# A change to a kernel

A Trainium2 kernel in Tile for eight cores. Each change is traced through the code before it is run; then its result is given, and at the end why.

## The inputs

From the reference program:

~~~python
D_MODEL = 1024
BATCH = 1
SEQ = 1024
DEPTH = 1
MIX_WIDTH = D_MODEL
ATT_WIDTH = MIX_WIDTH // 2
GMLP_WIDTH = MIX_WIDTH - ATT_WIDTH
ATT_HEAD_DIM = 64
N_ATT_HEADS = ATT_WIDTH // ATT_HEAD_DIM
N_GMLP_GROUPS = 8
GMLP_GROUP_DIM = GMLP_WIDTH // N_GMLP_GROUPS
CHUNK = 128
Q_BLOCK = 128
D_FF = 2816
CONV_WIDTH = 3
EPS = 1e-6
Q_END = ATT_WIDTH
K_END = 2 * ATT_WIDTH
V_END = 3 * ATT_WIDTH
U_END = V_END + GMLP_WIDTH
G_END = U_END + GMLP_WIDTH
IN_COLS = G_END + N_ATT_HEADS
kernel_name = "fox_gmlp_convffn_hybrid"
_drawn_inputs = setup_float32
def setup_float32(seed: int = 0) -> dict:
    key = jax.random.key(0)
    ks = jax.random.split(key, 16)
    f32 = jnp.float32
    x = jax.random.normal(ks[0], (BATCH, SEQ, D_MODEL), f32)
    norm_mix_g = 1.0 + 0.02 * jax.random.normal(ks[1], (DEPTH, D_MODEL), f32)
    w_in = jax.random.normal(ks[2], (DEPTH, D_MODEL, IN_COLS), f32) * D_MODEL ** -0.5
    b_forget = 2.0 + 0.5 * jax.random.normal(ks[3], (DEPTH, N_ATT_HEADS), f32)
    gmlp_norm_g = 1.0 + 0.02 * jax.random.normal(ks[4], (DEPTH, GMLP_WIDTH), f32)
    w_spatial = jax.random.normal(ks[5], (DEPTH, N_GMLP_GROUPS, CHUNK, CHUNK), f32) * CHUNK ** -0.5
    b_spatial = 1.0 + 0.1 * jax.random.normal(ks[6], (DEPTH, N_GMLP_GROUPS, CHUNK), f32)
    w_out = jax.random.normal(ks[7], (DEPTH, MIX_WIDTH, D_MODEL), f32) * MIX_WIDTH ** -0.5
    norm_ffn_g = 1.0 + 0.02 * jax.random.normal(ks[8], (DEPTH, D_MODEL), f32)
    w_up = jax.random.normal(ks[9], (DEPTH, D_MODEL, 2 * D_FF), f32) * D_MODEL ** -0.5
    conv_w = jax.random.normal(ks[10], (DEPTH, CONV_WIDTH, 2 * D_FF), f32) * CONV_WIDTH ** -0.5
    conv_b = 0.01 * jax.random.normal(ks[11], (DEPTH, 2 * D_FF), f32)
    w_down = jax.random.normal(ks[12], (DEPTH, D_FF, D_MODEL), f32) * D_FF ** -0.5
    norm_final_g = 1.0 + 0.02 * jax.random.normal(ks[13], (D_MODEL,), f32)
    return {"x": x, "norm_mix_g": norm_mix_g, "w_in": w_in, "b_forget": b_forget,
            "gmlp_norm_g": gmlp_norm_g, "w_spatial": w_spatial, "b_spatial": b_spatial,
            "w_out": w_out, "norm_ffn_g": norm_ffn_g, "w_up": w_up, "conv_w": conv_w,
            "conv_b": conv_b, "w_down": w_down, "norm_final_g": norm_final_g}
def setup_float32(seed=0):
    import zlib
    import numpy as np
    out = dict(_drawn_inputs(seed))
    spreads = {}
    factors = {'norm_mix_g': 3.543,
     'gmlp_norm_g': 8.0,
     'norm_ffn_g': 4.552,
     'conv_b': 22.153,
     'norm_final_g': 7.537}
    for name, (base, spread) in spreads.items():
        noise = np.random.default_rng([zlib.crc32(name.encode()), seed]).standard_normal(out[name].shape)
        drawn = base * np.exp(spread * noise) if base else spread * noise
        out[name] = __import__('jax').numpy.asarray(drawn.astype(out[name].dtype))
    for name, factor in factors.items():
        out[name] = (out[name] * factor).astype(out[name].dtype)
    return out
def setup_inputs():
    return {k: jnp.asarray(v).astype(jnp.bfloat16) for k, v in setup_float32(0).items()}
~~~

## The kernel

This version passes the check below.

~~~python
import concourse.bass as bass
from concourse import mybir
from concourse.libnrt import PhysicalAddress
from concourse.replica_groups import get_dma_mask_from_physical, logical_to_physical_core_id
from concourse.kernels.custom_comms.mesh import tile_mesh_allgather_device, tile_mesh_alltoall_device
AF = mybir.ActivationFunctionType
ALU = mybir.AluOpType
AX = mybir.AxisListType
BF = mybir.dt.bfloat16
F32 = mybir.dt.float32
G8 = [list(range(8))]
EPS = 1e-6
NEG = -1.0e30
def input_shard_spec():
    eight = ("core_a", "core_b", "hbm")
    return {
        "w_spatial": (None, eight, None, None),
        "b_spatial": (None, eight, None),
        "gmlp_norm_g": (None, eight),
        "b_forget": (None, eight),
    }
def kernel(tc, ins, outs):
    nc = tc.nc
    out = outs[0][0]
    x = ins["x"][0]
    w_in = ins["w_in"][0]
    w_out = ins["w_out"][0]
    w_up = ins["w_up"][0]
    w_down = ins["w_down"][0]
    E = mybir.EngineType
    with tc.sbuf_pool(name="sb", bufs=1) as sb, tc.sbuf_pool(name="wk", bufs=2) as wk, tc.psum_pool(
        name="pp", bufs=8
    ) as pp, tc.manual_schedule(engines={E.PE, E.Activation, E.DVE, E.SP}):
        TAGS = {"ps": 4, "nat": 3, "po": 1}
        def ps(dt=F32, shape=(128, 512), tag="ps"):
            return pp.tile(list(shape), dt, tag=tag, name=tag, bufs=TAGS[tag])
        identf = sb.tile([128, 128], F32, name="identf")
        ident = sb.tile([128, 128], BF, name="ident")
        triu = sb.tile([128, 128], F32, name="triu")
        onesf = sb.tile([128, 128], F32, name="onesf")
        onesb = sb.tile([1, 128], BF, name="onesb")
        maskq = sb.tile([128, 128], BF, name="maskq")
        pairs = sb.tile([128, 128], F32, name="pairs")
        quads = sb.tile([128, 128], F32, name="quads")
        epst = sb.tile([128, 1], F32, name="epst")
        zb = sb.tile([128, 512], BF, name="zb")
        w_in_sb = sb.tile([128, 8, 321], BF, name="w_in_sb", tag="early0")
        w_out_sb = sb.tile([128, 8, 1024], BF, name="w_out_sb")
        w_up_sb = sb.tile([128, 8, 704], BF, name="w_up_sb")
        w_dn_sb = [sb.tile([128, 3, 1024], BF, name=f"wd{r}") for r in range(6)] + [None, None]
        xt = sb.tile([128, 4, 1024], BF, name="xt", tag="early1")
        xr = [sb.tile([128, 512], BF, name=f"xr{h}") for h in range(2)]
        rows = sb.tile([17, 128], BF, name="rows")
        prow = sb.tile([1, 1024 + 65], BF, name="prow")
        cw = sb.tile([4, 704], BF, name="cw")
        wsp = sb.tile([128, 128], BF, name="wsp")
        gate = sb.tile([1, 8], BF, name="gate")
        nc.scalar.preload_act_table_set("natural_log_exp_and_others")
        nc.sync.dma_start(out=xt[:, 0, :], in_=x[0:128, :])
        nc.sync.dma_start(out=xt[:, 1, :], in_=x[128:256, :])
        nc.sync.dma_start(out=rows[0:8, :], in_=ins["norm_mix_g"][0].rearrange("(t p) -> t p", p=128))
        nc.sync.dma_start(out=xt[:, 2, :], in_=x[256:384, :])
        nc.sync.dma_start(out=rows[8:16, :], in_=ins["norm_ffn_g"][0].rearrange("(t p) -> t p", p=128))
        nc.sync.dma_start(out=rows[16:17, :], in_=ins["b_spatial"][0])
        nc.sync.dma_start(out=xt[:, 3, :], in_=x[384:512, :])
        pid = nc.sync.partition_id()
        nc.vector.memset(zb[:], 0.0)
        nc.vector.memset(identf[:], 0.0)
        nc.vector.memset(onesf[:], 1.0)
        nc.vector.memset(onesb[:], 1.0)
        nc.vector.memset(epst[:], EPS)
        nc.gpsimd.affine_select(out=identf[:], in_=identf[:], compare_op=ALU.not_equal, fill=1.0, base=0,
                                pattern=[[-1, 128]], channel_multiplier=1)
        nc.vector.tensor_copy(ident[:], identf[:])
        nc.gpsimd.affine_select(out=maskq[:], in_=zb[:, 0:128], compare_op=ALU.is_ge, fill=NEG, base=0,
                                pattern=[[-1, 128]], channel_multiplier=1)
        nc.gpsimd.affine_select(out=triu[:], in_=onesf[:], compare_op=ALU.is_ge, fill=0.0, base=0,
                                pattern=[[1, 128]], channel_multiplier=-1)
        for m, n in ((pairs, 64), (quads, 32)):
            for a in range(0, 128, n):
                nc.gpsimd.tensor_copy(m[a:a + n, :].rearrange("p (b f) -> p b f", f=n),
                                      identf[a:a + n, a:a + n].unsqueeze(1).to_broadcast([n, 128 // n, n]))
        def load_xr(h):
            for c in range(2):
                nc.sync.dma_start(out=xr[h][c * 64:(c + 1) * 64, :],
                                  in_=x[bass.ds(pid * 64 + h * 512, 64), c * 512:(c + 1) * 512])
        w_in_v = w_in.rearrange("(t p) c -> p t c", p=128)
        def load_w_in():
            nc.sync.dma_start(out=w_in_sb[:, :, 320:321], in_=w_in_v[:, :, bass.ds(pid + 2560, 1)])
            for dst, src in ((128, 1536), (192, 2048), (256, 1024), (0, 0), (64, 512)):
                nc.sync.dma_start(out=w_in_sb[:, :, dst:dst + 64], in_=w_in_v[:, :, bass.ds(pid * 64 + src, 64)])
        nc.gpsimd.dma_start(out=prow[:, 0:64], in_=ins["gmlp_norm_g"][:, :])
        nc.gpsimd.dma_start(out=prow[:, 64:65], in_=ins["b_forget"][:, :])
        nc.gpsimd.dma_start(out=wsp[:], in_=ins["w_spatial"][0, 0])
        nc.gpsimd.dma_start(out=prow[:, 65:65 + 1024], in_=ins["norm_final_g"][:].unsqueeze(0))
        def load_cw():
            for a in range(2):
                nc.sync.dma_start(out=cw[0:3, a * 352:(a + 1) * 352],
                                  in_=ins["conv_w"][0][:, bass.ds(pid * 352 + a * 2816, 352)])
                nc.sync.dma_start(out=cw[3:4, a * 352:(a + 1) * 352],
                                  in_=ins["conv_b"][0:1, bass.ds(pid * 352 + a * 2816, 352)])
        def load_w_out():
            for r in range(0, 8, 4):
                for a in range(2):
                    w_o = w_out[a * 512 + r * 64:a * 512 + r * 64 + 256, :].rearrange("(r p) n -> p r n", p=64)
                    nc.sync.dma_start(out=w_out_sb[a * 64:(a + 1) * 64, r:r + 4], in_=w_o)
        def load_w_up():
            w_up_v = w_up.rearrange("(t p) c -> p t c", p=128)
            for a in range(2):
                nc.sync.dma_start(out=w_up_sb[:, :, a * 352:(a + 1) * 352],
                                  in_=w_up_v[:, :, bass.ds(pid * 352 + a * 2816, 352)])
        def load_w_dn(r0, r1):
            for r in range(r0, r1):
                if r >= 6:
                    w_dn_sb[r] = sb.tile([128, 3, 1024], BF, name=f"wd{r}", tag=f"early{r - 6}")
                nc.sync.dma_start(out=w_dn_sb[r][:, 0:2, :],
                                  in_=w_down[r * 352:r * 352 + 256, :].rearrange("(t p) n -> p t n", p=128))
                nc.sync.dma_start(out=w_dn_sb[r][0:96, 2, :], in_=w_down[r * 352 + 256:r * 352 + 352, :])
        def hold(i, ap):
            nc.sync.dma_start(out=gate[:, i:i + 1], in_=ap)
        par = sb.tile([128, 17], F32, name="par")
        bc65 = sb.tile([128, 65], F32, name="bc65")
        wsT = sb.tile([128, 128], BF, name="wsT")
        def params0():
            p0 = ps()
            nc.tensor.matmul(p0[:, 0:17], lhsT=rows[:], rhs=ident[0:17, 0:17], start=True, stop=True)
            nc.vector.tensor_copy(par[:], p0[:, 0:17])
        def params1():
            p1 = ps()
            nc.tensor.matmul(p1[:, 0:65], lhsT=onesb[:], rhs=prow[:, 0:65], start=True, stop=True)
            nc.vector.tensor_copy(bc65[:], p1[:, 0:65])
            p2 = ps(BF, (128, 1024))
            nc.tensor.transpose(p2[:, 0:128], wsp[:], ident[:])
            nc.vector.tensor_tensor(wsT[:], p2[:, 0:128], triu[:], ALU.mult)
        qa = sb.tile([66, 1024], BF, name="qa")
        ka = sb.tile([66, 1024], BF, name="ka")
        vaug = sb.tile([128, 8, 65], BF, name="vaug")
        uv = sb.tile([128, 8, 128], BF, name="uv")
        z = sb.tile([128, 8], F32, name="z")
        nlf = sb.tile([128, 8], F32, name="nlf")
        pref = sb.tile([128, 9], F32, name="pref")
        chl = sb.tile([128, 8, 2], BF, name="chl")
        mixN = [sb.tile([128, 4, 128], BF, name=f"mixN{h}") for h in range(2)]
        mixT = [sb.tile([128, 512], BF, name=f"mixT{h}") for h in range(2)]
        mixr = [sb.tile([128, 8, 64], BF, name=f"mixr{h}") for h in range(2)]
        h2 = [sb.tile([128, 512], F32, name=f"h2_{h}") for h in range(2)]
        hs0 = [sb.tile([128, 512], BF, name=f"hs0_{h}") for h in range(2)]
        hs = [sb.tile([128, 512], BF, name=f"hsend{h}") for h in range(2)]
        xT = [sb.tile([128, 8, 512], BF, name=f"xT{h}", tag=f"xT{h}") for h in range(2)]
        hr = [sb.tile([128, 8, 512], BF, name=f"hrecv{h}") for h in range(2)]
        hc = sb.tile([128, 6, 2 + 1024], BF, name="hc")
        acts = [sb.tile([128, 3, 512], BF, name=f"acts{h}") for h in range(2)]
        actr = [sb.tile([128, 8, 3, 64], BF, name=f"actr{h}") for h in range(2)]
        osend = [sb.tile([128, 512], BF, name="os0"), sb.tile([128, 2, 256], BF, name="os1")]
        h2q = sb.tile([128, 2, 256], F32, name="h2q")
        gfinq = sb.tile([128, 256], F32, name="gfinq")
        cwT = sb.tile([128, 6, 4], F32, name="cwT")
        gfin = sb.tile([128, 512], F32, name="gfin")
        def fills():
            nc.vector.memset(pref[:, 0:1], 0.0)
            nc.gpsimd.memset(qa[64:66, :], 1.0)
            nc.gpsimd.memset(vaug[:, :, 64:65], 1.0)
            nc.gpsimd.memset(hc[:, :, 0:2], 0.0)
            for h in range(2):
                nc.gpsimd.memset(acts[h][96:128, 2, :], 0.0)
        def rsqrt_mean(dst, src, dim):
            nc.scalar.activation(dst, src, AF.Ln, scale=1.0 / dim, bias=epst[:])
            nc.scalar.activation(dst, dst, AF.Exp, scale=-0.5)
        def sumsq(src):
            junk = wk.tile([128, 512], BF, name="junk2", tag="junk2")
            s1 = wk.tile([128, 1], F32, name="s1", tag="s1")
            nc.scalar.activation(junk[:], src, AF.Square, accum_out=s1[:])
            return s1
        def row_rstd(s1, pr=None):
            p = ps(tag="nat")
            nc.tensor.matmul(p[:, 0:1], lhsT=(pairs if pr is None else pr)[:], rhs=s1[:], start=True, stop=True)
            s3 = wk.tile([128, 1], F32, name="s3", tag="s3")
            rsqrt_mean(s3[:], p[:, 0:1], 1024.0)
            return s3
        nts = {}
        def nt_hn(key, src, s3):
            nts[key] = wk.tile([128, 512], BF, name="hn", tag="hn")
            nc.vector.tensor_scalar(nts[key][:], src, s3[:], None, ALU.mult)
        def nt_tr(key):
            tp = ps(BF, (128, 4, 2, 64), "nat")
            for d in range(4):
                nc.tensor.transpose(tp[:, d], nts[key][:, d * 128:(d + 1) * 128], ident[:])
            nts[key] = tp
        def nt_ev(key, gain, dst):
            nc.vector.tensor_tensor(dst.rearrange("p (c d f) -> p d c f", c=2, d=4), nts[key][:],
                                    gain.rearrange("p (c d) -> p d c", c=2).unsqueeze(3).to_broadcast(
                                        [128, 4, 2, 64]), ALU.mult)
        def gather(dst, src):
            tile_mesh_allgather_device(tc, dst, src, "R p f -> S p R f", replica_groups=G8)
        xs = {}
        def x_sq(t):
            junk = wk.tile([128, 1024], BF, name="junk4", tag="ptT", bufs=3)
            s1 = wk.tile([128, 1], F32, name="s1x", tag="s1x", bufs=4)
            s3 = wk.tile([128, 1], F32, name="s3x", tag="s3x", bufs=4)
            nc.scalar.activation(junk[:], xt[:, t, :], AF.Square, accum_out=s1[:])
            rsqrt_mean(s3[:], s1[:], 1024.0)
            xs[t] = s3
        def x_hn(t):
            hn = wk.tile([128, 1024], BF, name="hn4", tag="pt", bufs=3)
            nc.vector.tensor_scalar(hn[:], xt[:, t, :], xs[t][:], None, ALU.mult)
            xs[t] = hn
        def x_tr(t):
            tp = ps(BF, (128, 8, 128))
            for k in range(8):
                nc.tensor.transpose(tp[:, k], xs[t][:, k * 128:(k + 1) * 128], ident[:])
            xs[t] = tp
        def x_ev(t):
            nc.vector.tensor_tensor(xT[0][:, :, t * 128:(t + 1) * 128], xs[t][:],
                                    par[:, 0:8].unsqueeze(2).to_broadcast([128, 8, 128]), ALU.mult)
        def stage0_send(h):
            nt_ev("x", par[:, 0:8], hs0[h][:])
            tile_mesh_allgather_device(tc, xT[h][:].rearrange("p k (r f) -> p k r f", r=8),
                                       hs0[h][:].rearrange("p (k f) -> p k f", k=8), "R p k f -> S p k R f",
                                       replica_groups=G8)
        def warm(n, src):
            p = ps()
            for i in range(n):
                nc.tensor.matmul(p[:], lhsT=zb[:, 0:128], rhs=src, start=(i == 0), stop=(i == n - 1))
        pns = {}
        def nat(h, t, k0=0, k1=8):
            if t % 2 == 0 and k0 == 0:
                pns[h, t // 2] = ps(F32, (128, 2, 193), "nat")
            pn = pns[h, t // 2]
            for kt in range(k0, k1):
                nc.tensor.matmul(pn[:, t % 2, :], lhsT=xT[h][:, kt, t * 128:(t + 1) * 128],
                                 rhs=w_in_sb[:, kt, 128:321], start=(kt == 0), stop=(kt == 7))
        def zadd(h, tt):
            T = 4 * h + 2 * tt
            nc.vector.tensor_scalar(z[:, T:T + 2], pns[h, tt][:, :, 192], bc65[:, 64:65], None, ALU.add)
        def vcopy(h):
            for tt in range(2):
                T = 4 * h + 2 * tt
                nc.vector.tensor_copy(vaug[:, T:T + 2, 0:64], pns[h, tt][:, :, 128:192])
        def gelu(h, tt):
            T = 4 * h + 2 * tt
            nc.scalar.activation(uv[:, T:T + 2, :], pns[h, tt][:, :, 0:128], AF.Gelu_apprx_tanh)
        def qk(h, k0, k1):
            if k0 == 0:
                pns[h, "q"] = ps()
            for kt in range(k0, k1):
                nc.tensor.matmul(pns[h, "q"][:], lhsT=w_in_sb[:, kt, 0:128], rhs=xT[h][:, kt, :],
                                 start=(kt == 0), stop=(kt == 7))
        def qk_out(h, i):
            cols = slice(h * 512, h * 512 + 512)
            pq = pns[h, "q"]
            if i == 0:
                nc.scalar.mul(qa[0:64, cols], pq[0:64, :], 0.125)
            else:
                nc.scalar.copy(ka[0:64, cols], pq[64:128, :])
        def forget1(h):
            t4 = slice(4 * h, 4 * h + 4)
            ab = wk.tile([128, 4], F32, name="ab", tag="ab")
            ex = wk.tile([128, 4], F32, name="ex", tag="ex")
            ln = wk.tile([128, 4], F32, name="ln", tag="ln")
            mn = wk.tile([128, 4], F32, name="mn", tag="mn")
            nc.vector.tensor_scalar(mn[:], z[:, t4], 0.0, None, ALU.min)
            nc.vector.scalar_tensor_tensor(ab[:], mn[:], 2.0, z[:, t4], ALU.mult, ALU.subtract)
            nc.scalar.activation(ex[:], ab[:], AF.Exp)
            nc.scalar.activation(ln[:], ex[:], AF.Ln, bias=1.0)
            pns[h, "f"] = (ln, mn)
        def forget2(h):
            t4 = slice(4 * h, 4 * h + 4)
            ln, mn = pns[h, "f"]
            nc.vector.tensor_tensor(nlf[:, t4], ln[:], mn[:], ALU.subtract)
            nc.vector.tensor_tensor_scan(pref[:, 4 * h + 1:4 * h + 5], onesf[:, 0:4], nlf[:, t4],
                                         pref[:, 4 * h:4 * h + 1], ALU.mult, ALU.add)
        def forget3(h):
            t4 = slice(4 * h, 4 * h + 4)
            pc = ps()
            nc.tensor.matmul(pc[:, 0:4], lhsT=triu[:], rhs=nlf[:, t4], start=True, stop=False)
            nc.tensor.matmul(pc[:, 0:4], lhsT=onesf[:], rhs=pref[:, t4], start=False, stop=True)
            nc.vector.tensor_copy(chl[:, t4, 0], pc[:, 0:4])
            nc.vector.tensor_tensor(chl[:, t4, 1], pc[:, 0:4], chl[:, t4, 0], ALU.subtract)
        def crow_mm(h):
            pr = ps()
            for t in range(4):
                nc.tensor.matmul(pr[64:66, t * 128:(t + 1) * 128], lhsT=chl[:, 4 * h + t, :], rhs=ident[:],
                                 start=True, stop=True)
            pns[h, "c"] = pr
        def crow_out(h):
            nc.vector.tensor_copy(ka[64:66, h * 512:h * 512 + 512], pns[h, "c"][64:66, :])
        vns = [None, None]
        def gmlp1a_v(h):
            t4 = slice(4 * h, 4 * h + 4)
            sq = wk.tile([128, 4, 64], F32, name="sq", tag="sq")
            nc.gpsimd.tensor_tensor(sq[:], uv[:, t4, 64:128], uv[:, t4, 64:128], ALU.mult)
            sg_ss = wk.tile([128, 4], F32, name="sg_ss", tag="sg_ss")
            nc.vector.reduce_sum(sg_ss[:], sq[:], axis=AX.X)
            pns[h, "ss"] = sg_ss
            vg = wk.tile([128, 4, 64], F32, name="vg", tag="vg")
            nc.gpsimd.tensor_tensor(vg[:], uv[:, t4, 64:128], bc65[:, 0:64].unsqueeze(1).to_broadcast([128, 4, 64]),
                                    ALU.mult)
            pns[h, "vg"] = vg
        def gmlp1a_s(h):
            rs = wk.tile([128, 4], F32, name="sg_rs", tag="sg_rs")
            rsqrt_mean(rs[:], pns[h, "ss"][:], 64.0)
            pns[h, "rs"] = rs
        def gmlp1b(h):
            vns[h] = wk.tile([128, 4, 64], BF, name="vn", tag="vn")
            nc.gpsimd.tensor_tensor(vns[h][:], pns[h, "vg"][:],
                                    pns[h, "rs"][:].unsqueeze(2).to_broadcast([128, 4, 64]), ALU.mult)
        def gmlp2(h):
            t4 = slice(4 * h, 4 * h + 4)
            pm = ps(F32, (128, 4, 64), "nat")
            nc.tensor.matmul(pm[:], lhsT=wsT[:], rhs=vns[h][:], start=True, stop=True)
            nc.vector.scalar_tensor_tensor(mixN[h][:, :, 64:128], pm[:], par[:, 16:17], uv[:, t4, 0:64], ALU.add,
                                           ALU.mult)
        pts, ptTs, pos = {}, {}, [None, None]
        def att_s(h, i):
            T = 4 * h + i
            parts = []
            for c in range(h + 1):
                w = 512 if c < h else (i + 1) * 128
                p = ps()
                nc.tensor.matmul(p[:, 0:w], lhsT=qa[:, T * 128:T * 128 + 128], rhs=ka[:, c * 512:c * 512 + w],
                                 start=True, stop=(c < h))
                if c == h:
                    nc.tensor.matmul(p[:, w - 128:w], lhsT=ident[:], rhs=maskq[:], start=False, stop=True)
                parts.append((p, c, w))
            pts[h, i] = parts
        def att_m(h, i):
            mx = wk.tile([128, 2], F32, name="mx", tag="mx", bufs=4)
            for p, c, w in pts[h, i]:
                nc.vector.reduce_max(mx[:, c:c + 1], p[:, 0:w], axis=AX.X, negate=True)
            if h:
                nc.vector.tensor_tensor(mx[:, 0:1], mx[:, 0:1], mx[:, 1:2], ALU.min)
            pts[h, i, "m"] = mx
        def att_e(h, i):
            pt = wk.tile([128, 1024], BF, name="pt", tag="pt", bufs=3)
            for p, c, w in pts[h, i]:
                nc.scalar.activation(pt[:, c * 512:c * 512 + w], p[:, 0:w], AF.Exp, bias=pts[h, i, "m"][:, 0:1])
            pts[h, i] = pt
        def att_t(h, i):
            n = 4 * h + i + 1
            tp = ps(BF, (128, 1024), "nat" if h else "ps")
            for j in range(n):
                nc.tensor.transpose(tp[:, j * 128:(j + 1) * 128], pts[h, i][:, j * 128:(j + 1) * 128], ident[:])
            pts[h, i] = tp
        def att_c(h, i):
            n = 4 * h + i + 1
            pT = wk.tile([128, 1024], BF, name="ptT", tag="ptT", bufs=3)
            if h and i < 1:
                nc.scalar.copy(pT[:, 0:n * 128], pts[h, i][:, 0:n * 128])
            else:
                nc.vector.tensor_copy(pT[:, 0:n * 128], pts[h, i][:, 0:n * 128])
            ptTs[h, i] = pT
        def att_v(h, i):
            n = 4 * h + i + 1
            if i == 0:
                pos[h] = ps(F32, (128, 4, 65), "po")
            for j in range(n):
                nc.tensor.matmul(pos[h][:, i, :], lhsT=ptTs[h, i][:, j * 128:(j + 1) * 128], rhs=vaug[:, j, :],
                                 start=(j == 0), stop=(j == n - 1))
        def finish_att(h):
            rec = wk.tile([128, 4], F32, name="rec", tag="rec")
            nc.vector.reciprocal(rec[:], pos[h][:, :, 64])
            nc.vector.tensor_tensor(mixN[h][:, :, 0:64], pos[h][:, :, 0:64],
                                    rec[:].unsqueeze(2).to_broadcast([128, 4, 64]), ALU.mult)
        def finish_mix(h):
            tp = ps(BF, (128, 4, 128))
            for t in range(4):
                nc.tensor.transpose(tp[:, t, :], mixN[h][:, t, :], ident[:])
            nc.vector.tensor_copy(mixT[h][:].rearrange("p (a b) -> p a b", a=4), tp[:])
        def exchange1(h):
            tile_mesh_alltoall_device(tc, mixr[h][:], mixT[h][:].rearrange("p (s f) -> p s f", s=8),
                                      "R p S f -> S p R f", replica_groups=G8)
        s1s, s3s = [None, None], [None, None]
        def stage3_mm(h, r0=0, r1=8):
            if r0 == 0:
                s1s[h] = ps()
            p = s1s[h]
            for r in range(r0, r1):
                for c in range(2):
                    nc.tensor.matmul(p[c * 64:(c + 1) * 64, :], lhsT=mixr[h][:, r, :],
                                     rhs=w_out_sb[:, r, c * 512:(c + 1) * 512], start=(r == 0), stop=(r == 7))
        def stage3_add(h):
            nc.vector.tensor_tensor(h2[h][:], s1s[h][:], xr[h][:], ALU.add)
            s1s[h] = sumsq(h2[h][:])
        def stage3_rs(h):
            s3s[h] = row_rstd(s1s[h])
        def stage3_hn(h):
            nt_hn(h, h2[h][:], s3s[h])
        def stage3_send(h):
            nt_ev(h, par[:, 8:16], hs[h][:])
            gather(hr[h][:], hs[h][:])
        def conv_params():
            pw = ps()
            for ct in range(6):
                n = 96 if ct % 3 == 2 else 128
                c0 = (ct // 3) * 352 + (ct % 3) * 128
                nc.tensor.matmul(pw[0:n, ct * 4:ct * 4 + 4], lhsT=cw[:, c0:c0 + n], rhs=ident[0:4, 0:4], start=True,
                                 stop=True)
            for a in range(2):
                nc.vector.tensor_copy(cwT[:, a * 3:a * 3 + 2, :].rearrange("p a b -> p (a b)"),
                                      pw[:, a * 12:a * 12 + 8])
                nc.vector.tensor_copy(cwT[0:96, a * 3 + 2, :], pw[0:96, a * 12 + 8:a * 12 + 12])
        def gain_params():
            pg = ps()
            for c in range(2):
                nc.tensor.matmul(pg[c * 64:(c + 1) * 64, :], lhsT=onesb[:, 0:64],
                                 rhs=prow[:, 65 + c * 512:65 + (c + 1) * 512], start=True, stop=True)
            nc.scalar.copy(gfin[:], pg[:])
            pg = ps()
            for c in range(4):
                nc.tensor.matmul(pg[c * 32:(c + 1) * 32, 0:256], lhsT=onesb[:, 0:32],
                                 rhs=prow[:, 65 + c * 256:65 + (c + 1) * 256], start=True, stop=True)
            nc.scalar.copy(gfinq[:], pg[:, 0:256])
        def split_h2():
            for q in range(2):
                for c in range(4):
                    nc.sync.dma_start(out=h2q[c * 32:(c + 1) * 32, q, :],
                                      in_=h2[1][(c // 2) * 64 + q * 32:(c // 2) * 64 + q * 32 + 32,
                                                (c % 2) * 256:(c % 2) * 256 + 256])
        ys = {}
        ups = {}
        def up_mm(h, ft, a, k0=0, k1=8):
            n = 96 if ft == 2 else 128
            c0 = a * 352 + ft * 128
            if k0 == 0:
                ups[h, ft, a] = ps()
            for kt in range(k0, k1):
                nc.tensor.matmul(ups[h, ft, a][0:n, :], lhsT=w_up_sb[:, kt, c0:c0 + n],
                                 rhs=hr[h][:, :, kt * 64:(kt + 1) * 64], start=(kt == 0), stop=(kt == 7))
        def up_post(h, ft, a):
            b = 2 + h * 512
            n = 96 if ft == 2 else 128
            ct = a * 3 + ft
            p = ups[h, ft, a]
            nc.scalar.copy(hc[0:n, ct, b:b + 512], p[0:n, :])
            y0 = wk.tile([128, 512], BF, name="y0", tag="y0")
            y1 = wk.tile([128, 512], BF, name="y1", tag="y1")
            y2 = wk.tile([128, 512], BF, name="y2", tag="y2")
            nc.scalar.activation(y0[0:n], p[0:n, :], AF.Identity, scale=cwT[0:n, ct, 2:3], bias=cwT[0:n, ct, 3:4])
            nc.vector.scalar_tensor_tensor(y1[0:n], hc[0:n, ct, b - 1:b + 511], cwT[0:n, ct, 1:2], y0[0:n],
                                           ALU.mult, ALU.add)
            nc.vector.scalar_tensor_tensor(y2[0:n], hc[0:n, ct, b - 2:b + 510], cwT[0:n, ct, 0:1], y1[0:n],
                                           ALU.mult, ALU.add)
            ys[a] = y2
        def up(h, ft, a):
            up_mm(h, ft, a)
            up_post(h, ft, a)
        def glu(h, ft):
            n = 96 if ft == 2 else 128
            sl = wk.tile([128, 512], BF, name="sl", tag="sl")
            nc.scalar.activation(sl[0:n], ys[1][0:n], AF.Silu)
            nc.vector.tensor_tensor(acts[h][0:n, ft, :], sl[0:n], ys[0][0:n], ALU.mult)
        def stage4(h):
            for ft in range(3):
                up(h, ft, 1)
                up(h, ft, 0)
                glu(h, ft)
        def exchange3(h):
            tile_mesh_alltoall_device(tc, actr[h][:], acts[h][:].rearrange("p t (s f) -> p t s f", s=8),
                                      "R p t S f -> S p R t f", replica_groups=G8)
        def norm_out(p, res, n, dst, pr):
            h3 = wk.tile([128, 512], F32, name="h3", tag="h3")
            nc.vector.tensor_tensor(h3[:, 0:n], p, res, ALU.add)
            junk = wk.tile([128, 512], BF, name="junk2", tag="junk2")
            s1 = wk.tile([128, 1], F32, name="s1", tag="s1")
            nc.scalar.activation(junk[:, 0:n], h3[:, 0:n], AF.Square, accum_out=s1[:])
            s3 = row_rstd(s1, pr)
            return h3, s3
        def stage5(h):
            p = ps()
            for r in range(8):
                for t in range(3):
                    n = 96 if t == 2 else 128
                    for c in range(2):
                        nc.tensor.matmul(p[c * 64:(c + 1) * 64, :], lhsT=actr[h][0:n, r, t, :],
                                         rhs=w_dn_sb[r][0:n, t, c * 512:(c + 1) * 512], start=(r == 0 and t == 0),
                                         stop=(r == 7 and t == 2))
            h3, s3 = norm_out(p[:], h2[h][:], 512, None, pairs)
            nc.vector.scalar_tensor_tensor(osend[h][:], h3[:], s3[:], gfin[:], ALU.mult, ALU.mult)
        def stage5q(q):
            p = ps()
            for r in range(8):
                for t in range(3):
                    n = 96 if t == 2 else 128
                    for c in range(4):
                        nc.tensor.matmul(p[c * 32:(c + 1) * 32, 0:256], lhsT=actr[1][0:n, r, t, q * 32:q * 32 + 32],
                                         rhs=w_dn_sb[r][0:n, t, c * 256:(c + 1) * 256], start=(r == 0 and t == 0),
                                         stop=(r == 7 and t == 2), tile_position=(0, c * 32))
            h3, s3 = norm_out(p[:, 0:256], h2q[:, q, :], 256, None, quads)
            nc.vector.scalar_tensor_tensor(osend[1][:, q, :], h3[:, 0:256], s3[:], gfinq[:], ALU.mult, ALU.mult)
        def send_root(cc, h):
            for arm in tc.SwitchCoreId([mybir.EngineType.Pool]):
                rank = arm.logical % 8
                root = PhysicalAddress.from_phys(
                    logical_to_physical_core_id(arm.logical - rank, arm.node_id_4), node_id=arm.node_id_4)
                cc.remote_dma(hr[h][:, rank, :], osend[h][:], remote_sem=cc.sems[h], pid=root.pnc,
                              routing_id=root.rid,
                              dma_engine_mask=get_dma_mask_from_physical(arm.pa.phys, root.phys))
                if rank == 0:
                    cc.wait_inc(cc.sems[h], 96, acquire=[hr[h][:]])
        def store(h):
            for c in range(2):
                o = out[h * 512:(h + 1) * 512, c * 512:(c + 1) * 512].rearrange("(r p) n -> p r n", p=64)
                nc.sync.dma_start(out=o, in_=hr[h][c * 64:(c + 1) * 64])
        def send_q(cc, q):
            inc = cc.remote_dma_broadcast_einops(oq[q][:], osend[1][:, q, :], remote_sem=cc.sems[1 + q],
                                                 repeat="R p f -> S p R f")
            cc.wait_inc(cc.sems[1 + q], inc, acquire=[oq[q][:]])
        def store_q(q):
            o = out[512:1024, :].rearrange("(r q p) (c n) -> q c p r n", q=2, p=32, c=4)
            for c in range(4):
                nc.sync.dma_start(out=o[q, c], in_=oq[q][c * 32:(c + 1) * 32])
        fills()
        warm(8, zb[:])
        x_sq(0)
        x_sq(1)
        x_hn(0)
        params0()
        x_tr(0)
        load_xr(1)
        load_w_in()
        x_sq(2)
        x_hn(1)
        x_tr(1)
        x_ev(0)
        warm(2, zb[:])
        x_sq(3)
        x_hn(2)
        x_tr(2)
        x_ev(1)
        warm(2, zb[:])
        xr1s = sumsq(xr[1][:])
        x_hn(3)
        x_tr(3)
        x_ev(2)
        xr1s = row_rstd(xr1s)
        params1()
        nat(0, 0)
        nat(0, 1)
        x_ev(3)
        nt_hn("x", xr[1][:], xr1s)
        nat(0, 2)
        nat(0, 3)
        nt_tr("x")
        zadd(0, 0)
        zadd(0, 1)
        forget1(0)
        stage0_send(1)
        load_xr(0)
        load_cw()
        hold(0, xT[1][0:1, 0, 0:1])
        load_w_out()
        qk(0, 0, 6)
        forget2(0)
        forget3(0)
        qk(0, 6, 8)
        crow_mm(0)
        nc.scalar.preload_act_table_set("gelu_apprx_tanh_and_others")
        qk_out(0, 0)
        qk_out(0, 1)
        crow_out(0)
        gelu(0, 0)
        gelu(0, 1)
        nc.scalar.preload_act_table_set("natural_log_exp_and_others")
        conv_params()
        warm(1, zb[:])
        att_s(0, 0)
        att_s(0, 1)
        att_m(0, 0)
        att_e(0, 0)
        att_s(0, 2)
        att_m(0, 1)
        att_e(0, 1)
        att_s(0, 3)
        nat(1, 0)
        att_m(0, 2)
        att_e(0, 2)
        att_m(0, 3)
        att_e(0, 3)
        vcopy(0)
        gmlp1a_v(0)
        gmlp1a_s(0)
        gmlp1b(0)
        att_t(0, 0)
        att_c(0, 0)
        nat(1, 1)
        att_t(0, 1)
        att_c(0, 1)
        att_v(0, 0)
        att_t(0, 2)
        att_c(0, 2)
        att_v(0, 1)
        att_t(0, 3)
        att_c(0, 3)
        att_v(0, 2)
        nat(1, 2, 0, 3)
        zadd(1, 0)
        att_v(0, 3)
        gmlp2(0)
        nat(1, 2, 3, 8)
        finish_att(0)
        nat(1, 3, 0, 2)
        finish_mix(0)
        exchange1(0)
        hold(2, mixr[0][0:1, 0, 0:1])
        load_w_up()
        load_w_dn(0, 1)
        nat(1, 3, 2, 8)
        zadd(1, 1)
        forget1(1)
        qk(1, 0, 6)
        forget2(1)
        forget3(1)
        qk(1, 6, 8)
        nc.scalar.preload_act_table_set("gelu_apprx_tanh_and_others")
        gelu(1, 0)
        gelu(1, 1)
        crow_mm(1)
        qk_out(1, 0)
        qk_out(1, 1)
        crow_out(1)
        nc.scalar.preload_act_table_set("natural_log_exp_and_others")
        stage3_mm(0)
        vcopy(1)
        gmlp1a_v(1)
        stage3_add(0)
        att_s(1, 0)
        att_m(1, 0)
        att_s(1, 1)
        stage3_rs(0)
        att_e(1, 0)
        att_m(1, 1)
        stage3_hn(0)
        nt_tr(0)
        stage3_send(0)
        gmlp1a_s(1)
        gmlp1b(1)
        att_s(1, 2)
        att_e(1, 1)
        att_t(1, 0)
        att_c(1, 0)
        att_m(1, 2)
        att_s(1, 3)
        att_e(1, 2)
        att_m(1, 3)
        att_t(1, 1)
        att_c(1, 1)
        att_v(1, 0)
        gmlp2(1)
        att_e(1, 3)
        att_v(1, 1)
        att_t(1, 2)
        att_c(1, 2)
        att_t(1, 3)
        att_v(1, 2)
        att_c(1, 3)
        up_mm(0, 0, 1, 0, 2)
        att_v(1, 3)
        up_mm(0, 0, 1, 2, 4)
        finish_att(1)
        up_mm(0, 0, 1, 4, 5)
        finish_mix(1)
        up_mm(0, 0, 1, 5, 8)
        exchange1(1)
        hold(4, hr[0][0:1, 0, 0:1])
        load_w_dn(1, 3)
        hold(3, mixr[1][0:1, 0, 0:1])
        load_w_dn(3, 4)
        up_post(0, 0, 1)
        up_mm(0, 0, 0)
        stage3_mm(1)
        stage3_add(1)
        up_mm(0, 1, 1, 0, 6)
        stage3_rs(1)
        up_mm(0, 1, 1, 6, 8)
        stage3_hn(1)
        up_mm(0, 1, 0, 0, 4)
        nt_tr(1)
        stage3_send(1)
        up_mm(0, 1, 0, 4, 8)
        up_post(0, 0, 0)
        glu(0, 0)
        up_post(0, 1, 1)
        up_post(0, 1, 0)
        glu(0, 1)
        up(0, 2, 1)
        up(0, 2, 0)
        glu(0, 2)
        exchange3(0)
        hold(5, hr[1][0:1, 0, 0:1])
        split_h2()
        load_w_dn(4, 8)
        gain_params()
        stage4(1)
        exchange3(1)
        nc.scalar.preload_act_table_set("natural_log_exp_and_others")
        oq = [sb.tile([128, 8, 256], BF, name=f"oq{q}", tag=f"xT{q}") for q in range(2)]
        with tc.collective(replica_groups=G8, shared_outs=[hr[0][:], oq[0][:], oq[1][:]], sems=3) as cc:
            stage5(0)
            send_root(cc, 0)
            store(0)
            stage5q(0)
            send_q(cc, 0)
            store_q(0)
            stage5q(1)
            send_q(cc, 1)
            store_q(1)
~~~

## The check

Each version is built for the chip and then run in the instruction-level simulator with its race detector on. The run must end, and the outputs must be finite and agree with the reference within bounds. A version can fail by a data race, a semaphore race, a deadlock, NaN or inf, wrong values, a read of memory that it has not written, or a refusal by the build. The simulator fills memory that was never written with NaN and refuses most reads of bytes that still belong to an earlier tile. Tile gives a tile its slot at its first write; tiles of one tag take their slots in the order in which the code first writes them, while other ready work may be reordered; a deadlock over slots is found when the kernel is built.

## Change 1, to the kernel above

~~~diff
--- before.py
+++ after.py
@@ -457,58 +457,56 @@
         def exchange3(h):
             tile_mesh_alltoall_device(tc, actr[h][:], acts[h][:].rearrange("p t (s f) -> p t s f", s=8),
                                       "R p t S f -> S p R t f", replica_groups=G8)
-        def norm_out(p, res, n, dst, pr):
+        fin = {}
+        def stage5(key, r0, r1):
+            half, q = key
+            w = 64 if half == 0 else 32
+            n = 512 if half == 0 else 256
+            if r0 == 0:
+                fin[key] = ps()
+            p = fin[key]
+            for r in range(r0, r1):
+                for t in range(3):
+                    k = 96 if t == 2 else 128
+                    for c in range(128 // w):
+                        nc.tensor.matmul(p[c * w:(c + 1) * w, 0:n], lhsT=actr[half][0:k, r, t, q * w:q * w + w],
+                                         rhs=w_dn_sb[r][0:k, t, c * n:(c + 1) * n], start=(r == 0 and t == 0),
+                                         stop=(r == 7 and t == 2), tile_position=(0, c * w))
+        def stage5_sq(key):
+            half, q = key
+            n = 512 if half == 0 else 256
             h3 = wk.tile([128, 512], F32, name="h3", tag="h3")
-            nc.vector.tensor_tensor(h3[:, 0:n], p, res, ALU.add)
+            nc.vector.tensor_tensor(h3[:, 0:n], fin[key][:, 0:n], h2[0][:] if half == 0 else h2q[:, q, :], ALU.add)
             junk = wk.tile([128, 512], BF, name="junk2", tag="junk2")
             s1 = wk.tile([128, 1], F32, name="s1", tag="s1")
             nc.scalar.activation(junk[:, 0:n], h3[:, 0:n], AF.Square, accum_out=s1[:])
-            s3 = row_rstd(s1, pr)
-            return h3, s3
-        def stage5(h):
-            p = ps()
-            for r in range(8):
-                for t in range(3):
-                    n = 96 if t == 2 else 128
-                    for c in range(2):
-                        nc.tensor.matmul(p[c * 64:(c + 1) * 64, :], lhsT=actr[h][0:n, r, t, :],
-                                         rhs=w_dn_sb[r][0:n, t, c * 512:(c + 1) * 512], start=(r == 0 and t == 0),
-                                         stop=(r == 7 and t == 2))
-            h3, s3 = norm_out(p[:], h2[h][:], 512, None, pairs)
-            nc.vector.scalar_tensor_tensor(osend[h][:], h3[:], s3[:], gfin[:], ALU.mult, ALU.mult)
-        def stage5q(q):
-            p = ps()
-            for r in range(8):
-                for t in range(3):
-                    n = 96 if t == 2 else 128
-                    for c in range(4):
-                        nc.tensor.matmul(p[c * 32:(c + 1) * 32, 0:256], lhsT=actr[1][0:n, r, t, q * 32:q * 32 + 32],
-                                         rhs=w_dn_sb[r][0:n, t, c * 256:(c + 1) * 256], start=(r == 0 and t == 0),
-                                         stop=(r == 7 and t == 2), tile_position=(0, c * 32))
-            h3, s3 = norm_out(p[:, 0:256], h2q[:, q, :], 256, None, quads)
-            nc.vector.scalar_tensor_tensor(osend[1][:, q, :], h3[:, 0:256], s3[:], gfinq[:], ALU.mult, ALU.mult)
-        def send_root(cc, h):
+            fin[key] = (h3, s1)
+        def stage5_out(key):
+            half, q = key
+            n = 512 if half == 0 else 256
+            h3, s1 = fin[key]
+            s3 = row_rstd(s1, pairs if half == 0 else quads)
+            dst = osend[0][:] if half == 0 else osend[1][:, q, :]
+            nc.vector.scalar_tensor_tensor(dst, h3[:, 0:n], s3[:], gfin[:] if half == 0 else gfinq[:], ALU.mult,
+                                           ALU.mult)
+        def send_root(cc, i, dst, src):
             for arm in tc.SwitchCoreId([mybir.EngineType.Pool]):
                 rank = arm.logical % 8
                 root = PhysicalAddress.from_phys(
                     logical_to_physical_core_id(arm.logical - rank, arm.node_id_4), node_id=arm.node_id_4)
-                cc.remote_dma(hr[h][:, rank, :], osend[h][:], remote_sem=cc.sems[h], pid=root.pnc,
+                cc.remote_dma(dst[:, rank, :], src, remote_sem=cc.sems[i], pid=root.pnc,
                               routing_id=root.rid,
                               dma_engine_mask=get_dma_mask_from_physical(arm.pa.phys, root.phys))
                 if rank == 0:
-                    cc.wait_inc(cc.sems[h], 96, acquire=[hr[h][:]])
-        def store(h):
+                    cc.wait_inc(cc.sems[i], 96, acquire=[dst[:]])
+        def store0():
             for c in range(2):
-                o = out[h * 512:(h + 1) * 512, c * 512:(c + 1) * 512].rearrange("(r p) n -> p r n", p=64)
-                nc.sync.dma_start(out=o, in_=hr[h][c * 64:(c + 1) * 64])
-        def send_q(cc, q):
-            inc = cc.remote_dma_broadcast_einops(oq[q][:], osend[1][:, q, :], remote_sem=cc.sems[1 + q],
-                                                 repeat="R p f -> S p R f")
-            cc.wait_inc(cc.sems[1 + q], inc, acquire=[oq[q][:]])
-        def store_q(q):
+                o = out[0:512, c * 512:(c + 1) * 512].rearrange("(r p) n -> p r n", p=64)
+                nc.sync.dma_start(out=o, in_=hr[0][c * 64:(c + 1) * 64])
+        def store_q(q, engs):
             o = out[512:1024, :].rearrange("(r q p) (c n) -> q c p r n", q=2, p=32, c=4)
             for c in range(4):
-                nc.sync.dma_start(out=o[q, c], in_=oq[q][c * 32:(c + 1) * 32])
+                engs[c % len(engs)].dma_start(out=o[q, c], in_=oq[q][c * 32:(c + 1) * 32])
         fills()
         warm(8, zb[:])
         x_sq(0)
@@ -626,7 +624,9 @@
         att_s(1, 0)
         att_m(1, 0)
         att_s(1, 1)
+        warm(2, zb[:])
         stage3_rs(0)
+        warm(3, zb[:])
         att_e(1, 0)
         att_m(1, 1)
         stage3_hn(0)
@@ -695,12 +695,21 @@
         nc.scalar.preload_act_table_set("natural_log_exp_and_others")
         oq = [sb.tile([128, 8, 256], BF, name=f"oq{q}", tag=f"xT{q}") for q in range(2)]
         with tc.collective(replica_groups=G8, shared_outs=[hr[0][:], oq[0][:], oq[1][:]], sems=3) as cc:
-            stage5(0)
-            send_root(cc, 0)
-            store(0)
-            stage5q(0)
-            send_q(cc, 0)
-            store_q(0)
-            stage5q(1)
-            send_q(cc, 1)
-            store_q(1)
+            A, B, C = (0, 0), (1, 0), (1, 1)
+            stage5(A, 0, 8)
+            stage5_sq(A)
+            stage5(B, 0, 5)
+            stage5_out(A)
+            send_root(cc, 0, hr[0], osend[0][:])
+            store0()
+            stage5(B, 5, 8)
+            stage5_sq(B)
+            stage5(C, 0, 5)
+            stage5_out(B)
+            send_root(cc, 1, oq[0], osend[1][:, 0, :])
+            store_q(0, [nc.sync])
+            stage5(C, 5, 8)
+            stage5_sq(C)
+            stage5_out(C)
+            send_root(cc, 2, oq[1], osend[1][:, 1, :])
+            store_q(1, [nc.sync, nc.scalar])
~~~

### Trace

**Step 1. Hunks in diff order.**
- Hunk 1a: `norm_out`, `stage5(h)` and `stage5q` become `stage5(key, r0, r1)`, `stage5_sq` and `stage5_out`. They touch PSUM tags `ps` and `nat`, SBUF tags `h3`, `junk2`, `s1`, `s3`, and `osend`, `h2q`, `gfin`, `gfinq`.
- Hunk 1b: `send_root(cc, i, dst, src)` takes its buffers as arguments. `send_q` (a broadcast to all cores) goes. `store0` and `store_q(q, engs)` replace the old stores.
- Hunk 2: `warm(2, zb[:])` goes before `stage3_rs(0)` and `warm(3, zb[:])` after it. Each takes one PSUM tile of tag `ps`.
- Hunk 3: the tail is interleaved over keys A, B, C, with `send_root` on semaphores 0, 1, 2, targets `hr[0]`, `oq[0]`, `oq[1]`, and the last store split over `nc.sync` and `nc.scalar`.

**Step 2. Matmul shapes in the new `stage5`.** For A, w=64 and n=512. At r=0, t=0, k=128, c goes 0, 1, and the output is `p[0:64]` then `p[64:128]`. The lhsT is `actr[0][0:128, 0, 0, 0:64]`, the rhs columns are 0:512 then 512:1024, and `tile_position` is (0,0) then (0,64). At r=4, t=2, k=96 and both flags are off. At r=7, t=2, stop is set. For C, q=1 and w=32, so lhsT columns are 32:64, n=256, c runs 0..3, and positions are (0,0) to (0,96). The row position 0 matches operands starting at partition 0, and the column position matches the output start, as the Trainium skill's TensorE page asks. An output of 512 fp32 is exactly one bank. Does each column group's `start` clear another's bits? The zero region is bank by 32-partition quadrant, and the groups lie in different quadrants, so the sums stand. Shapes are legal.

**Step 3. Tail tags.** The `ps` tiles are A, B, C, one each. B is opened at r=0..4 and closed at 5..7 with `fin[key]` still holding the PSUM tile, because `fin[key] = (h3, s1)` is only set in `stage5_sq`. `h3` and `s1` have two slots. The order of writes is A, B, C; A's last reader is `stage5_out(A)`, written before `stage5_sq(B)`, so C's write finds A's slot free. No cycle over slots arises in the tail.

**Step 4. `gfin`, `h2q`, `osend`.** `gain_params()` and `split_h2()` write the first two before the collective. `osend[1][:, 0, :]` and `[:, 1, :]` are written by `stage5_out(B)` and `(C)` before each send. Names resolve, and shapes [128,256] match `oq[q][:, rank, :]`.

**Step 5. The new warm calls and the four `ps` slots.** `TAGS = {"ps": 4, "nat": 3, "po": 1}`; the total is 8 banks, so there is no spare. The code around the insertion runs `stage3_add(0)`, `att_s(1, 0)`, `att_m(1, 0)`, `att_s(1, 1)`, then `warm(2)`. In `att_s` with h=1, `for c in range(h + 1)` runs c=0 and c=1, each with `p = ps()`. So `att_s(1,0)` takes two slots and `att_s(1,1)` two more: four of four.

Are any freed before `warm(2)` writes? The tiles of (1,0) are read by `att_m` (`reduce_max`) and then by `att_e` (`AF.Exp` from `p[:, 0:w]`). `att_e(1, 0)` comes after both warms. The tiles of (1,1) are read later still. So the first matmul of `warm(2)`, into a fifth `ps` tile, needs the Exp activations of `att_e(1,0)` to finish.

**Step 6. What `att_e(1,0)` waits on.** It runs on the Activation engine. Ahead of it in written order on that engine are the two activations of `rsqrt_mean` in `row_rstd(s1s[0])`, called by `stage3_rs(0)`. The first reads `p[:, 0:1]`, written by the `pairs` matmul on TensorE. That matmul is written after `warm(2)`. The engines are listed in `tc.manual_schedule(engines={E.PE, E.Activation, E.DVE, E.SP})`, so PE and Activation are taken here to keep their written order.

The chain is: `warm(2)` on PE waits for a slot; the slot waits for `att_e(1,0)` on Activation; that stands behind `rsqrt_mean`; that waits for the `pairs` matmul; that stands behind `warm(2)`. The chain closes on itself.

**Step 7. Could an older tile supply the slot?** The earlier `ps` tiles are `pns[1,"q"]`, forget's `pc`, `crow_mm(1)` and `s1s[0]` of `stage3_mm(0)`. Whatever their state, the four `att_s` tiles are first written before `warm`'s tile, and `warm` comes after them in that tag, so all four slots then belong to scores. Does the unchanged code escape? There `stage3_rs(0)` takes a `nat` tile, not `ps`, so the `pairs` matmul needs no score slot, and the next `ps` tile comes with `att_s(1, 2)`, after `att_e(1,0)`. The escape is specific, and the inserted `warm(2)` removes it.

`warm(3)` alone would wait for `att_e(1,0)` without a cycle: the `pairs` matmul precedes it on PE, so Activation can proceed. The fault is in the first of the two calls.

**Step 8. Could reordering break the cycle?** Only if PE could move the `pairs` matmul ahead of `warm(2)`, or Activation move the Exp ahead of `rsqrt_mean`. Both engines are named as manually scheduled. The body of `manual_schedule` is not printed; its name and the hand-interleaved code support written order.

**Step 9. `oq` on the other seven cores.** The removed broadcast wrote `oq[q]` on every core. Now `send_root` writes only the root's copy, and only `rank == 0` waits. `store_q` still runs on every core and reads all of `oq[q]`, whose bytes previously belonged to `xT{q}`. On a non-root core no send lands there. `hr[0]` differs: `stage3_send(0)` filled it on every core. This is a probable stale-tile read, met only when the run reaches the tail.

**Step 10. Semaphores and stores.** Each of the three sends has its own semaphore. The 96 was already paired with this sender set and `dma_engine_mask`, which depends on the cores and not on size; 128 partitions remain in each send. The Activation queue may issue plain DMAs as the hardware-generated kind. Nothing further is found here.

**Step 11. Weighing.** The slot cycle at `warm(2)` is fixed by written order and is found while the kernel is built, before any simulated read. The unwritten `oq` on non-root cores ranks second. The forecast is a deadlock over the `ps` slots; the residue of doubt is whether manual scheduling truly holds PE and Activation to written order.

Verdict before the run: it deadlocks (chance of passing: 4 in 100).

### Result

The version deadlocked.

~~~text
concourse.bass_interp.DeadlockException: Deadlock detected!
Tile ps_644 (needed by I-645, InstMatmult from kernel.py::223) is waiting for a slot of tag 'ps' (without tag= or offset=, a tile's tag is its name) of pool 'pp' (bufs=4); all of that tag's slots are held by ps_630, ps_632, ps_639, ps_641.
If the tiles on a line above must be live at the same time, raise bufs= for their tag or give some of them another tag.
Core 0, ins I-646, InstMatmult from kernel.py::223 deadlocked waiting for instruction I-645, InstMatmult from kernel.py::223 to start in instruction I-646
Core 0, ins I-648, InstMatmult from kernel.py::176 deadlocked waiting for instruction I-646, InstMatmult from kernel.py::223 to start in instruction I-648
Core 0, ins I-650, InstActivation from kernel.py::167 deadlocked waiting for instruction I-648, InstMatmult from kernel.py::176 to complete in instruction I-650
Core 0, ins I-651, InstActivation from kernel.py::168 deadlocked waiting for instruction I-650, InstActivation from kernel.py::167 to complete in instruction I-651
Core 0, ins I-653, InstMatmult from kernel.py::223 deadlocked waiting for instruction I-648, InstMatmult from kernel.py::176 to start in instruction I-653
Core 0, ins I-653, InstMatmult from kernel.py::223 deadlocked waiting for instruction I-645, InstMatmult from kernel.py::223 to start in instruction I-653
Core 0, ins I-655, InstMatmult from kernel.py::223 deadlocked waiting for instruction I-645, InstMatmult from concourse/ker
~~~

## Trying a fix

Steps 5 to 7 hold: `ps_644`, needed by I-645 (line 223), is the tile of `warm(2)`; I-648 is the `pairs` matmul, I-650 and I-651 `rsqrt_mean`. The four holders are likely the score tiles. The message is cut. Both warms need tag `nat`, whose earlier readers all precede them.

~~~diff
--- before.py
+++ after.py
@@ -218,6 +218,6 @@
                                        hs0[h][:].rearrange("p (k f) -> p k f", k=8), "R p k f -> S p k R f",
                                        replica_groups=G8)
-        def warm(n, src):
-            p = ps()
+        def warm(n, src, tag="ps"):
+            p = ps(tag=tag)
             for i in range(n):
                 nc.tensor.matmul(p[:], lhsT=zb[:, 0:128], rhs=src, start=(i == 0), stop=(i == n - 1))
@@ -625,7 +625,7 @@
         att_m(1, 0)
         att_s(1, 1)
-        warm(2, zb[:])
+        warm(2, zb[:], "nat")
         stage3_rs(0)
-        warm(3, zb[:])
+        warm(3, zb[:], "nat")
         att_e(1, 0)
         att_m(1, 1)
~~~

The earlier `nat` tiles are read by `gelu`, `zadd`, `vcopy(1)` and `gmlp2(0)`, all written before the warms, so `warm(2)` waits for nothing behind it. The warms and `row_rstd` fill three slots; `nt_tr(0)` reuses the first after its matmuls. PSUM stays at 8 banks. The risk is the fault of step 9, now reachable: seven cores store an `oq` that no send filled. That leaves the outcome slightly better than even. Chance of passing: 56 in 100.

The patched version read memory that it had not written, or went out of bounds.

~~~text
concourse.bass_interp.WorkerFailure: Worker process crashed during simulation: 5 (exit code 1), 7 (exit code 1)
Worker 5 raised RuntimeError: Attempt to read data for sbuf tensor oq1_1093 (id: 187) accessed memory that's potentially conflicting with
- xT1_189 (line 149, id: 56)
(The other workers' errors are in this exception's `raised`, and on stderr.)
~~~

### A second try, on top of the first

The deadlock is gone, and the fault that it hid, step 9's, now shows. Workers 5 and 7 crashed; worker 5 read `oq1_1093` while its bytes still belonged to `xT1_189` (line 149). The change replaced the broadcast of `send_q` by `send_root`, which fills `oq[q]` on the root only, yet `store_q` reads `oq[q]` on every core. `oq[0]` over `xT0` has the same gap. `hr[0]` escapes because `stage3_send(0)` wrote it on every core. A repair must write both `oq` tiles locally on each core before the sends, keeping the root-only traffic. A memset of each before the collective does so. Both tiles are in `shared_outs`, so peers' writes should follow it.

~~~diff
--- before.py
+++ after.py
@@ -695,4 +695,6 @@
         nc.scalar.preload_act_table_set("natural_log_exp_and_others")
         oq = [sb.tile([128, 8, 256], BF, name=f"oq{q}", tag=f"xT{q}") for q in range(2)]
+        for q in range(2):
+            nc.vector.memset(oq[q][:], 0.0)
         with tc.collective(replica_groups=G8, shared_outs=[hr[0][:], oq[0][:], oq[1][:]], sems=3) as cc:
             A, B, C = (0, 0), (1, 0), (1, 1)
~~~

Each memset gives the bytes of `xT{q}` to `oq[q]` after its last reader, so all eight cores store written, finite data, and the root stores what the sends bring. DVE runs it before `stage5_out`, on which each send waits. New risks are a remote write not ordered after the root's memset, and the untested count of 96 for the smaller sends. `hr[0]`, reused the same way, speaks against the first, and the mask-based count against the second. Chance of passing: 84 in 100.

The patched version passed the check.

The run confirms both patches together, though not on a chip; the order between the root's memset and the peers' writes was not tested alone. The first patch removes the deadlock, and both keep the root-only sends. The second only makes the refused read one of written bytes: seven cores still store `oq` rows that no send fills, now zeros, where the removed broadcast gave them the result rows. Restricting `store_q` to the root would remove those reads without a memset, so the second try's "must write both `oq` tiles" was too strong; that was not run. The message named `oq1` alone, so `oq0`'s memset is not proven necessary. The first try's "Both warms need tag `nat`" was also too strong: only `warm(2)` closes the cycle.

## Why change 1 failed

The deciding rule for the deadlock comes from the message and the code: a tile waits for a slot of its tag, and the listed engines keep written order. Before the change `stage3_rs(0)` took a `nat` tile with no `ps` tile written between `att_s(1, 1)` and `att_e(1, 0)`.

The second rule, from the check, is that for most reads a tile's bytes must have been written as that tile's on the core that reads them, and not still belong to an earlier tile. The removed broadcast wrote `oq` on every core.

The build stops at the deadlock while the instructions are being ordered, so no program exists and nothing reaches a chip.

The trace in hindsight. Steps 5 and 6 decided the deadlock, and step 9 foresaw the second fault, which the first try's run then showed. Step 8 rested on the unprinted body of `manual_schedule`; the message supports written order on TensorE, where the `pairs` matmul waits for a warm matmul to start with no data between them. On Activation the printed wait between the two `rsqrt_mean` activations is also a data dependency through `s3`, so written order there is supported only by the deadlock itself: an Exp of `att_e(1, 0)` free to move ahead would have freed a slot.

Step 10's account of `96` and the mask rested on unprinted code; the patched version passed with that count on all three sends. Step 7's claim that `warm(3)` alone makes no cycle was not run, since both warms moved to `nat` together.

To carry over. When a filler matmul that takes a PSUM tile is inserted into hand-ordered queues, count the tag's live tiles at that point. If none is free, follow the reader that frees one back through its engine's queue, to see whether it waits for work written behind the filler. When a broadcast becomes a send to one core, check what every other core still reads from the target.
